# A change to a kernel

A Trainium2 kernel in raw Bass. Each change is traced through the code before it is run; then its result is given, and at the end why.

## The inputs

From the reference program:

~~~python
D_MODEL = 1024
BATCH = 1
SEQ = 512
DEPTH = 1
CTX_LEN = 256
GRID_W = 64
GDN_HEADS = 4
GDN_HEAD_DIM = 128
GDN_WIDTH = GDN_HEADS * GDN_HEAD_DIM
CONV_W = 5
CHUNK = 64
ROPE_BASE = 10000.0
NA_HEADS = 8
NA_HEAD_DIM = 64
NA_WIDTH = NA_HEADS * NA_HEAD_DIM
NA_ROWS = 8
NA_COLS = 16
MIX_WIDTH = GDN_WIDTH + NA_WIDTH
IN_COLS = 4 * GDN_WIDTH + 4 * GDN_HEADS + 3 * NA_WIDTH
N_EXPERTS = 16
CAPACITY_FACTOR = 2
D_EXPERT = 1024
EPS = 1e-6
DEPTH_2 = 2
N_META = 16
D_MIX = D_MODEL
D_POOL = D_MIX // 4
D_CONV = D_MIX // 4
D_RET = D_MIX - D_POOL - D_CONV
POOL_WINDOWS = (2, 4, 8, 16)
N_POOL_GROUPS = len(POOL_WINDOWS)
POOL_GROUP = D_POOL // N_POOL_GROUPS
CONV_WIDTH = 31
RET_HEADS = 4
RET_HEAD_DIM = D_RET // RET_HEADS
D_FF = ((8 * D_MODEL // 3 + 63) // 64) * 64
D_IN = D_POOL + 2 * D_CONV + 4 * D_RET
DEEPNORM_ALPHA = (2.0 * DEPTH_2) ** 0.25
DEEPNORM_BETA = (8.0 * DEPTH_2) ** -0.25
LN_EPS = 1e-5
_drawn_inputs = setup_inputs
def setup_inputs(seed=0):
    out = dict(first_inputs(seed))
    for name, value in second_inputs(seed + 1).items():
        if name != "x":
            out[name + "_2"] = value
    return out
def setup_inputs(seed=0):
    import zlib
    import numpy as np
    out = dict(_drawn_inputs(seed))
    spreads = {}
    factors = {'b_mod': 3.33,
     'norm_ffn': 2.715,
     'a_log': 3.447,
     'gdn_norm': 3.768,
     'na_rpb': 8.0,
     'pool_scale_2': 5.206,
     'conv_db_2': 8.0,
     'conv_ln_g_2': 6.159,
     'conv_ln_b_2': 8.0,
     'ret_gn_g_2': 5.336}
    for name, (base, spread) in spreads.items():
        noise = np.random.default_rng([zlib.crc32(name.encode()), seed]).standard_normal(out[name].shape)
        drawn = base * np.exp(spread * noise) if base else spread * noise
        out[name] = __import__('jax').numpy.asarray(drawn.astype(out[name].dtype))
    for name, factor in factors.items():
        out[name] = (out[name] * factor).astype(out[name].dtype)
    return out
~~~

## The kernel

This version passes the check below. Parts that the changes do not touch are left out, as marked.

~~~python
import numpy as np
import concourse.bass as bass
from concourse import mybir
from contextlib import ExitStack
F32 = mybir.dt.float32
F32R = mybir.dt.float32r
U32 = mybir.dt.uint32
ALU = mybir.AluOpType
ACT = mybir.ActivationFunctionType
AX = mybir.AxisListType
P = 128
D = 1024
DK = D // P
T, TC = 512, 256
TT, TCT, NT = T // P, TC // P, (T + TC) // P
HG, DH = 4, 128
HN, DN = 8, 64
GRID = 64
ROWS = T // GRID
# ... lines 20 to 23 left out
HALFP, NLEV = 64, 6
# ... lines 25 to 32 left out
L = T + NMETA
# ... lines 34 to 43 left out
RH, RD = 4, 128
# ... lines 45 to 53 left out
def table1():
# ... lines 55 to 60 left out
        for lev in range(NLEV):
# ... lines 62 to 67 left out
    row = np.floor(tok / GRID)[:, :, None] * inv
    col = (tok % GRID)[:, :, None] * inv
# ... lines 70 to 75 left out
def table2():
# ... lines 77 to 90 left out
    scale = float(RD) ** -0.5
# ... lines 92 to 105 left out
    out, at = {}, 0
# ... lines 107 to 112 left out
        self.arena, self.at, self.end, self.base = arena, start, end, base
# ... lines 114 to 125 left out
        self.nc, self.stack, self.held = nc, ExitStack(), []
# ... lines 127 to 148 left out
        PS = ctx.enter_context(nc.psum_tensor("PS", [P, 8, 512], F32))
# ... lines 150 to 163 left out
def first_block(E):
    nc, A, arena, PS, slots = (E[k] for k in ("nc", "A", "arena", "PS", "slots"))
# ... lines 166 to 170 left out
    B.at = RING * SLOT + HT_AT
    C = {k: tab[:, a:a + n] for k, (a, n) in o1.items()}
# ... lines 173 to 190 left out
    R = Map(arena, rest_at, E["TOTAL"])
# ... lines 192 to 236 left out
    def mod_biased(dve, j, bank):
        dve.wait_ge(part_ps, j + 1)
        dve.wait_ge(bias_in, 32 * (j // 4 + 1))
        nc.vector.tensor_tensor(part_of(j), PS[:, bank, :], brow[:, j % 4, :], ALU.add).then_inc(part_sb, 1)
# ... lines 241 to 248 left out
    def diagonal(dve, n, a, b):
        dve.wait_ge(sq_done, n + 1)
        nc.vector.tensor_scalar(rstd[:, a:b], ss[:, a:b], 1.0 / D, EPS, ALU.mult, ALU.add).then_inc(sq_sum, 1)
# ... lines 252 to 254 left out
        nc.vector.tensor_tensor(dg[:, a:b, :], over(C["ident"], b - a), spread(rstd[:, a:b], P), ALU.mult).then_inc(dg_sb, 1)
# ... lines 256 to 261 left out
    with nc.Block("modulate") as block:
# ... lines 263 to 281 left out
        def _(act):
# ... lines 283 to 289 left out
            def turned(u):
                t = XORD[u]
                act.wait_ge(tr_ps, 2 * u + 2)
                nc.scalar.activation(hT[:, 4:8, t * P:(t + 1) * P], PS[:, 5 + 2 * (u % 2), :].rearrange("p (a b) -> p a b", a=4),
                                     ACT.Copy).then_inc(tr_a, 1)
# ... lines 295 to 366 left out
def attention(E, V):
    nc, A, arena, PS, slots = (E[k] for k in ("nc", "A", "arena", "PS", "slots"))
    sem = V["sem"]
    used, C, hT, yT, sm = E["used"], V["C"], V["hT"], V["yT"], V["sm"]
    chunk_wait, load_chunk = V["chunk_wait"], V["load_chunk"]
    R = Map(arena, V["rest_at"], E["TOTAL"])
# ... lines 373 to 412 left out
    with nc.Block("na_project") as block:
# ... lines 414 to 476 left out
        def evacuate(eng, e, g, done):
# ... lines 478 to 485 left out
            dst = (nqT[:, m, :] if q else nkT[:, m, TC:]).rearrange("p (c r) -> p r c", r=ROWS)
# ... lines 487 to 491 left out
        def _(dve):
# ... lines 493 to 495 left out
            for g in range(len(groups)):
# ... lines 497 to 501 left out
                if second is not None:
                    dve.wait_ge(mod_ps, second - M0 + 1)
                    row = OUTROW[second // 2][:, (second % 2) * 512:(second % 2 + 1) * 512]
                    if second // 2 == 4:
                        if second == 8:
                            dve.wait_ge(nffn_in, 16)
                        nc.vector.scalar_tensor_tensor(row, PS[:, 7, :], 1.0, nffn[:, (second % 2) * 512:(second % 2 + 1) * 512],
                                                       ALU.add, ALU.mult).then_inc(mod_sb, 1)
# ... lines 510 to 547 left out
    with nc.Block("na_attend") as block:
        @block.sync
        def _(sp):
            sp.dma_start(nvs[0:64, :, :], nv[64:128, TCT:NT - 1, :]).then_inc(nvs_in, 16)
            sp.dma_start(nvs[64:128, :, :], nv[0:64, TCT + 1:NT, :]).then_inc(nvs_in, 16)
# ... lines 553 to 605 left out
        def _(dve):
            for i in range(N + LAG + 2):
                if i < N:
# ... lines 609 to 612 left out
                    for e in range(2):
                        nc.vector.tensor_tensor_reduce(out=sc[:, i % SCN, e * W:(e + 1) * W], in0=scores(i, e), in1=bias[:, i % BIASN, e * W:(e + 1) * W],
                                                       scale=-1.0, scalar=3e38, op0=ALU.add, op1=ALU.min,
# ... lines 616 to 646 left out
        def _(act):
            for i in range(N + LAG):
                if i < N:
                    for e in range(2):
# ... lines 651 to 655 left out
                        nc.scalar.activation(p, p, ACT.Exp, bias=nmx[:, x:x + 1], scale=-1.0, accum_out=rs[:, x:x + 1])
                        nc.scalar.drain().then_inc(sc_exp, 1)
                if i == 1:
                    act.wait_ge(vc_ps, 2)
                    nc.scalar.activation(nv[:, 1, :], PS[:, 7, :], ACT.Copy).then_inc(vc_a, 1)
                j = i - LAG
                if 0 <= j < N:
# ... lines 663 to 665 left out
                    nc.scalar.activation(pT[:, j % 2, W:2 * W], turned(1), ACT.Copy).then_inc(pt_a, 1)
def spread(ap, n):
    return ap.unsqueeze(2).to_broadcast([P, ap.shape[1], n])
def over(ap, h):
    return ap.unsqueeze(1).to_broadcast([ap.shape[0], h, ap.shape[1]])
def heads(ap, h=HG):
    return ap.rearrange("p (h d) -> p h d", h=h)
def delta_rule(E, V):
    nc, A, arena, PS, slots = (E[k] for k in ("nc", "A", "arena", "PS", "slots"))
    sem = PhaseSems(nc)
    used, C, hT, yT, sm = E["used"], V["C"], V["hT"], V["yT"], V["sm"]
    chunk_wait, load_chunk = V["chunk_wait"], V["load_chunk"]
    R = Map(arena, V["rest_at"], E["TOTAL"])
    ktok, qT, kT = R.take(NT, 512), R.take(HG, T), R.take(HG, NT * P)
# ... lines 680 to 684 left out
    OUTW = TC + 2 + T
# ... lines 686 to 703 left out
    tiles = {"q": list(range(TCT, NT)), "k": list(range(NT)), "v": list(range(NT))}
# ... lines 705 to 707 left out
    tri = {x: i for i, x in enumerate(trs)}
# ... lines 709 to 711 left out
    def acc_col(t):
        return t * P if t < TCT else 2 + t * P
# ... lines 714 to 716 left out
    for k, where in ([(k, EARLY) for k in ("DE", "Lm", "DX", "LT0", "XT")] + [(k, LATE) for k in ("GA", "AT0", "vb", "kbe", "kd", "qv")] +
                     [(k, X) for k in ("AT1", "LT1", "St")]):
        for d in range(2):
            B[d][k] = heads(where.take(512))
    for d in range(2):
        B[d]["GD"] = heads(sq[:, d, :])
    for d in range(2):
        for k, full in (("Xc", "DX"), ("XTc", "DX"), ("Ac", "GA")):
            at = HG * HALFP if k == "XTc" else 0
# ... lines 726 to 731 stand in the diff
    nq = 24
    eg, ed, gl, nbe = (sm[:, 620 + 48 * i:668 + 48 * i] for i in range(4))
    NS, NLEV_X = NLEV, NLEV - 1
    def quarters(ap):
        return ap[:, 0:HG * HALFP].rearrange("p (h n) -> p h n", h=HG)
    def col(x, d, t):
        return x[:, d * nq + t * HG:d * nq + t * HG + HG]
    def latent(d, s):
        return ORDER[d][s] >= TCT
# ... lines 741 to 744 left out
    (g_sb, k_sb, dm_sb, am_sb, x0_sb, de_sb, ae_sb, lt_sb, vn_sb, o_cp, l_sb, xt0_sb, a_sb, x_sb, xt_sb, at_sb, s_sb, o_add,
     ks_sb, qs_sb, r_sb, sg_sb) = ([sem(f"{x}{d}") for d in range(2)] for x in (
         "g_sb", "k_sb", "dm_sb", "am_sb", "x0_sb", "de_sb", "ae_sb", "lt_sb", "vn_sb", "o_cp", "l_sb", "xt0_sb", "a_sb",
         "x_sb", "xt_sb", "at_sb", "s_sb", "o_add", "ks_sb", "qs_sb", "r_sb", "sg_sb"))
# ... lines 749 to 756 left out
    def spread_decay(pool, s):
        for d in range(2):
# ... lines 759 to 761 left out
            nc.gpsimd.tensor_tensor(B[d]["GD"], spread(g[:, t, d * HG:d * HG + HG], P), over(C[STRICT_G[d]], HG),
                                    ALU.mult).then_inc(g_sb[d], 1)
    def mask_decay(pool, s):
        for d in range(2):
            t, b = ORDER[d][s], B[d]
            pool.wait_ge(de_sb[d], s + 1)
            nc.gpsimd.tensor_tensor(b["DE"], b["DE"], over(C[STRICT_L[d]], HG), ALU.mult)
            nc.gpsimd.drain()
            nc.gpsimd.tensor_tensor(b["DE"], b["DE"], spread(nb[:, t, d * HG:d * HG + HG], P), ALU.mult)
            nc.gpsimd.drain().then_inc(dm_sb[d], 1)
        for d in range(2):
            b = B[d]
            if latent(d, s):
                pool.wait_ge(ae_sb[d], s - 1)
                nc.gpsimd.tensor_tensor(b[f"AT{s % 2}"], b[f"AT{s % 2}"], over(C[INC[d]], HG), ALU.mult).then_inc(am_sb[d], 1)
    def first_inverse(pool, s):
        for d in range(2):
# ... lines 779 to 782 left out
            for r in HALVES:
                nc.gpsimd.drain()
                nc.gpsimd.tensor_tensor(b["Xc"][r, :, :], b["Lm"][r, :, r], over(C[f"lev{d}_0"][r, :], HG), ALU.mult)
            nc.gpsimd.drain()
            nc.gpsimd.tensor_tensor(b["Xc"], b["Xc"], over(C["half_ident"], HG), ALU.add).then_inc(x0_sb[d], 1)
    def state_keys(pe, s):
        for d in range(2):
            t = ORDER[d][s]
            pe.wait_ge(s_sb[d], s)
            if s >= 3:
                pe.wait_ge(o_cp[d], s - 2)
            for h in range(HG):
                last = nc.tensor.matmul(PS[:, 4 * d + 3, h * P:(h + 1) * P], kT[:, h, t * P:(t + 1) * P], B[d]["St"][:, h, :], start=True, stop=True)
# ... lines 796 to 802 left out
    def decay_turned(pe, s):
        for d in range(2):
            if latent(d, s):
                pe.wait_ge(de_sb[d], s + 1)
                for h in range(HG):
                    last = nc.tensor.matmul(PS[:, dbank(d, s), h * P:(h + 1) * P], B[d]["GD"][:, h, :], C[INC[d]], start=True, stop=True)
                last.then_inc(ad_ps[d], 1)
    def key_products(pe, s):
        for d in range(2):
# ... lines 812 to 816 left out
            for h in range(HG):
# ... lines 818 to 820 left out
    def turn_lower(pe, s):
        for d in range(2):
            pe.wait_ge(l_sb[d], s + 1)
            for h in range(HG):
# ... lines 825 to 830 left out
    def turned_lower(act, s):
        for d in range(2):
            act.wait_ge(lt_ps[d], s + 1)
            nc.scalar.activation(B[d][f"LT{s % 2}"], heads(PS[:, dbank(d, s), :]), ACT.Copy).then_inc(lt_sb[d], 1)
# ... lines 835 to 843 left out
            b = B[d]
            dve.wait_ge(kk_ps[d], s + 1)
            dve.wait_ge(dm_sb[d], s + 1)
            if s:
                dve.wait_ge(x0_sb[d], s)
            nc.vector.tensor_tensor(b["Lm"], heads(PS[:, dbank(d, s), :]), b["DE"], ALU.mult).then_inc(l_sb[d], 1)
    def first_inverse_turned(dve, s):
# ... lines 851 to 858 stand in the diff
            nc.vector.tensor_tensor(b["XTc"], b["XTc"], over(C["half_ident"], HG), ALU.add).then_inc(xt0_sb[d], 1)
    with nc.Block("gdn_project") as block:
        @block.sync
        def _(sp):
            for n in range(MODR + 6, W1N):
                load_chunk(sp, n)
            V["sem"].clear(sp)
        @block.gpsimd
        def _(pool):
            nc.gpsimd.memset(raw, 0.0).then_inc(pad_zero, 1)
            for c in "kq":
                for t in tiles[c]:
# ... lines 871 to 874 left out
                    src = qtok[:, t - TCT, :] if c == "q" else ktok[:, t, :]
# ... lines 876 to 882 left out
        def _(pe):
# ... lines 884 to 904 left out
            def transposes(kind, c):
                if kind == "T":
                    pe.wait_ge(silu_done, CHT * (cidx[c] + 1))
                for t in tiles[c]:
# ... lines 909 to 913 left out
                    for m in range(CHT):
                        if kind == "T":
                            src = acc[:, m, acc_col(t):acc_col(t) + P]
                        else:
                            src = (qtok[:, t - TCT, :] if c == "q" else ktok[:, t, :])[:, m * P:(m + 1) * P]
# ... lines 919 to 942 left out
            for d in range(2):
                gd = g[:, :, d * HG:d * HG + HG]
# ... lines 945 to 958 left out
        def _(act):
# ... lines 960 to 984 left out
            def evac_tr(kind, c):
                for t in tiles[c]:
# ... lines 987 to 989 left out
                    if kind == "B":
                        dst = qT[:, :, (t - TCT) * P:(t - TCT + 1) * P] if c == "q" else kT[:, :, t * P:(t + 1) * P]
                        nc.scalar.activation(dst, heads(src), ACT.Copy).then_inc(tk_sb, 1)
                    else:
                        dst = qtok[:, t - TCT, :] if c == "q" else (ktok if c == "k" else vtok)[:, t, :]
# ... lines 995 to 1006 left out
            nc.scalar.activation(abT.rearrange("p (a n) -> p a n", a=2), PS[:, 6:8, 0:384], ACT.Copy).then_inc(abt_sb, 1)
# ... lines 1008 to 1046 left out
        def _(dve):
            dve.wait_ge(small_in, 16 * 5)
            def conv(c):
                ci = cidx[c]
                lo = 2 + TC if c == "q" else 0
                for m in range(CHT):
# ... lines 1053 to 1055 left out
                    for w in range(CONV):
                        if w:
                            nc.vector.drain()
                        src, dst, k = raw[:, m, lo + w:OUTW + w], acc[:, m, lo:], convw[:, wcol[c] + m, w:w + 1]
# ... lines 1060 to 1064 left out
            def sums(c):
# ... lines 1066 to 1071 left out
                nc.vector.tensor_scalar(ssn[:, 0:4 * n], ssn[:, 0:4 * n], EPS, None, ALU.add).then_inc(nrm_ready, 1)
# ... lines 1073 to 1101 left out
            nc.vector.tensor_tensor(g, ab[:, :, 0:8], dtb.unsqueeze(1).to_broadcast([P, NT, 8]), ALU.add)
# ... lines 1103 to 1109 left out
            nc.vector.scalar_tensor_tensor(g.rearrange("p t n -> p (t n)"), g.rearrange("p t n -> p (t n)"), 0.0,
                                           t0.rearrange("p t n -> p (t n)"), ALU.max, ALU.add)
# ... lines 1112 to 1114 left out
            nc.vector.tensor_tensor(g, g, alog.unsqueeze(1).to_broadcast([P, NT, 8]), ALU.mult)
# ... lines 1116 to 1119 left out
            for d in range(2):
                nc.vector.tensor_tensor(nbe[:, d * nq:(d + 1) * nq].rearrange("p (t h) -> p t h", t=NT),
                                        eg[:, d * nq:(d + 1) * nq].rearrange("p (t h) -> p t h", t=NT),
                                        nb[:, :, d * HG:d * HG + HG], ALU.mult)
# ... lines 1124 to 1126 left out
            for d in range(2):
                near, far = FAR[d]
                nc.vector.memset(B[d]["XT"][far, :, near], 0.0)
    V["sem"].release()
    with nc.Block("delta") as block:
        @block.gpsimd
        def _(pool):
            def output_added(s):
                for d in range(2):
                    b, o = B[d], heads(o_at[ORDER[d][s] - TCT])
                    pool.wait_ge(o_cp[d], s - 1)
                    pool.wait_ge(qs_sb[d], s - 1)
                    nc.gpsimd.tensor_tensor(o, o, b["kbe"], ALU.add)
                    if s >= 4:
                        nc.gpsimd.drain()
                        nc.gpsimd.tensor_tensor(o, o, b["GD"], ALU.add)
                    nc.gpsimd.drain().then_inc(o_add[d], 1)
            pool.wait_ge(pre_ready, 1)
            for s in range(NT):
# ... lines 1146 to 1149 left out
                for d in range(2):
# ... lines 1151 to 1153 left out
                    nc.gpsimd.tensor_tensor(b["vb"], heads(vtok[:, t, :]), spread(beta[:, t, d * HG:d * HG + HG], P), ALU.mult)
                    if s + 1 < NT:
                        nc.gpsimd.tensor_tensor(b["kd"], heads(ktok[:, t, :]), spread(col(ed, d, t), P), ALU.mult)
                    nc.gpsimd.drain().then_inc(k_sb[d], 1)
                for d in range(2):
                    b = B[d]
                    if s:
                        pool.wait_ge(ks_sb[d], s)
                        nc.gpsimd.tensor_tensor(b["vb"], b["vb"], b["kbe"], ALU.add)
# ... lines 1163 to 1166 left out
                if 0 < s < NT - 1:
                    for d in range(2):
# ... lines 1169 to 1173 left out
                        nc.gpsimd.tensor_tensor(b["St"], b["St"], spread(col(gl, d, t), P), ALU.mult).then_inc(sg_sb[d], 1)
            for t in range(TT):
                nc.gpsimd.tensor_tensor(heads(gate[:, t, :]), heads(gate[:, t, :]), over(gnw, HG), ALU.mult)
# ... lines 1177 to 1180 left out
                nc.gpsimd.tensor_tensor(osq[t], heads(o_at[t]), heads(o_at[t]), ALU.mult).then_inc(fin_sq, 1)
        @block.tensor
        def _(pe):
            for s in range(NT):
                for lev in range(1, NS + 1):
                    for d in range(2):
                        b, q = B[d], 4 * d
                        if lev == 1:
                            pe.wait_ge(lt_sb[d], s + 1)
                            pe.wait_ge(x0_sb[d], s + 1)
                            if s > 2:
# ... lines 1192 to 1202 stand in the diff
                        last.then_inc(a_ps[d], 1)
                    for d in range(2):
                        t, q = ORDER[d][s], 4 * d
                        if lev == NS and latent(d, s):
                            for h in range(HG):
                                last = nc.tensor.matmul(PS[:, q + 1, h * P:(h + 1) * P], kT[:, h, t * P:(t + 1) * P],
                                                        qT[:, h, (t - TCT) * P:(t - TCT + 1) * P], start=True, stop=True)
                            last.then_inc(qk_ps[d], 1)
                    for d in range(2):
                        b, q = B[d], 4 * d
                        pe.wait_ge(a_sb[d], NS * s + lev)
                        if lev == 1:
                            pe.wait_ge(xt0_sb[d], s + 1)
                            if s:
                                pe.wait_ge(s_sb[d], s)
# ... lines 1218 to 1226 stand in the diff
                            dst = PS[:, q + 2, h * HALFP:(h + 1) * HALFP]
                            if lev < NS:
                                for r in HALVES:
                                    last = nc.tensor.matmul(dst[r, :], b["Ac"][r, h, :], b["XTc"][r, h, :], start=True, stop=True)
                            else:
                                near, far = FAR[d]
                                last = nc.tensor.matmul(dst[near, :], b["Ac"][far, h, :], b["XT"][far, h, far], start=True, stop=True)
                        last.then_inc(xt_ps[d], 1)
                    if lev == 1 and s:
                        state_keys(pe, s)
                    if s + 1 < NT:
                        if lev == 2:
                            decay(pe, s + 1)
                        elif lev == 3:
                            decay_turned(pe, s + 1)
                        elif lev == 4:
                            key_products(pe, s + 1)
                        elif lev == 5:
                            turn_lower(pe, s + 1)
                for d in range(2):
                    t, b, q = ORDER[d][s], B[d], 4 * d
                    if latent(d, s):
                        for h in range(HG):
                            last = nc.tensor.matmul(PS[:, q, h * P:(h + 1) * P], qT[:, h, (t - TCT) * P:(t - TCT + 1) * P], b["St"][:, h, :],
                                                    start=True, stop=True)
                        last.then_inc(qs_ps[d], 1)
                for d in range(2):
                    b, q = B[d], 4 * d
                    pe.wait_ge(xt_sb[d], NS * s + NS)
                    pe.wait_ge(r_sb[d], s + 1)
                    if s + 1 < NT:
                        pe.wait_ge(lt_sb[d], s + 2)
                    elif s:
                        pe.wait_ge(ks_sb[d], s)
                    for h in range(HG):
                        last = nc.tensor.matmul(PS[:, q + 3, h * P:(h + 1) * P], b["XT"][:, h, :], b["vb"][:, h, :], start=True, stop=True)
                    last.then_inc(vn_ps[d], 1)
                for d in range(2):
# ... lines 1265 to 1268 left out
                    if s + 1 < NT:
                        pe.wait_ge(k_sb[d], s + 1)
                        for h in range(HG):
                            last = nc.tensor.matmul(PS[:, q + 1, h * P:(h + 1) * P], b["kd"][:, h, :], b["qv"][:, h, :], start=True, stop=True)
                        last.then_inc(ds_ps[d], 1)
                for d in range(2):
                    b = B[d]
                    if latent(d, s):
                        for h in range(HG):
                            last = nc.tensor.matmul(PS[:, obank(d, s), h * P:(h + 1) * P], b[f"AT{s % 2}"][:, h, :], b["qv"][:, h, :],
                                                    start=True, stop=True)
                        last.then_inc(o_ps[d], 1)
            for t in (2, 3):
                for hf in range(OUTC):
                    chunk_wait(pe, W1N - OUTC + hf)
                    w = slots[(W1N - OUTC + hf) % RING1].rearrange("p (k n) -> p k n", k=DK)
                    for k in range(4, DK):
                        nc.tensor.matmul(PS[:, hf * 4 + t, :], yT[:, k, t * P:(t + 1) * P], w[:, k, :], start=(k == 4), stop=False)
            pe.wait_ge(fin_o, 1)
            for t in FORD:
                for h in range(HG):
                    last = nc.tensor.transpose(PS[:, FBANK[t], h * P:(h + 1) * P], o_at[t][:, h * P:(h + 1) * P], C["ident"])
                last.then_inc(fin_ps, 1)
        @block.scalar
        def _(act):
            for s in range(NT):
                for d in range(2 if s else 0):
# ... lines 1296 to 1299 left out
                    for h in range(HG):
                        nc.scalar.activation(b["kbe"][:, h, :], PS[:, 4 * d + 3, h * P:(h + 1) * P], ACT.Copy, scale=col(nbe, d, t)[:, h:h + 1])
                    nc.scalar.drain().then_inc(ks_sb[d], 1)
                if s + 1 < NT:
                    prepare(act, s + 1)
                for d in range(2):
                    act.wait_ge(vn_ps[d], s + 1)
                    nc.scalar.activation(B[d]["qv"], heads(PS[:, 4 * d + 3, :]), ACT.Copy).then_inc(vn_sb[d], 1)
                for d in range(2):
                    t, b, q = ORDER[d][s], B[d], 4 * d
                    if latent(d, s):
                        act.wait_ge(qs_ps[d], s - 1)
                        act.wait_ge(r_sb[d], s + 1)
                        for h in range(HG):
                            nc.scalar.activation(b["kbe"][:, h, :], PS[:, q, h * P:(h + 1) * P], ACT.Copy, scale=col(eg, d, t)[:, h:h + 1])
                        nc.scalar.drain().then_inc(qs_sb[d], 1)
                for d in range(2):
                    if latent(d, s) and s + 1 < NT:
                        act.wait_ge(o_ps[d], s - 1)
                        o = B[d]["GD"] if s >= 4 else heads(o_at[ORDER[d][s] - TCT])
                        nc.scalar.activation(o, heads(PS[:, obank(d, s), :]), ACT.Copy).then_inc(o_cp[d], 1)
            act.wait_ge(fin_ss, 1)
            nc.scalar.activation(ssn[:, 0:16], ssn[:, 0:16], ACT.Sqrt).then_inc(fin_rt, 1)
        @block.vector
        def _(dve):
            for s in range(NT):
                for lev in range(1, NS + 1):
                    for d in range(2):
                        b, q = B[d], 4 * d
                        dve.wait_ge(a_ps[d], NS * s + lev)
                        if lev < NS:
                            nc.vector.tensor_tensor(b["Ac"], quarters(PS[:, q, :]), over(C[f"lev{d}_{lev}"], HG), ALU.mult).then_inc(a_sb[d], 1)
                        else:
                            far = FAR[d][1]
                            nc.vector.tensor_copy(b["Ac"][far, :, :], quarters(PS[far, q, :])).then_inc(a_sb[d], 1)
                    if lev == NS - 1 and s + 1 < NT:
                        lower(dve, s + 1)
                    for d in range(2):
                        if lev == NS and latent(d, s):
                            dve.wait_ge(qk_ps[d], s - 1)
                            dve.wait_ge(am_sb[d], s - 1)
                            at = B[d][f"AT{s % 2}"]
                            nc.vector.tensor_tensor(at, heads(PS[:, 4 * d + 1, :]), at, ALU.mult).then_inc(at_sb[d], 1)
                    for d in range(2):
                        b, q = B[d], 4 * d
                        if lev < NS:
                            dve.wait_ge(x_ps[d], NLEV_X * s + lev)
                            nc.vector.tensor_tensor(b["Xc"], b["Xc"], quarters(PS[:, q + 1, :]), ALU.add).then_inc(x_sb[d], 1)
                        dve.wait_ge(xt_ps[d], NS * s + lev)
# ... lines 1349 to 1356 stand in the diff
                            nc.vector.tensor_copy(b["XT"][near, :, far], quarters(PS[near, q + 2, :])).then_inc(xt_sb[d], 1)
                if s + 1 < NT:
                    first_inverse_turned(dve, s + 1)
                for d in range(2):
                    t, b, q = ORDER[d][s], B[d], 4 * d
                    if s + 1 == NT:
                        o = heads(o_at[t - TCT])
                        dve.wait_ge(qs_sb[d], s - 1)
                        dve.wait_ge(o_add[1 - d], 1)
                        nc.vector.tensor_tensor(o, o, b["kbe"], ALU.add)
                        continue
                    dve.wait_ge(ds_ps[d], s + 1)
                    if s == 0:
                        nc.vector.tensor_copy(b["St"], heads(PS[:, q + 1, :])).then_inc(s_sb[d], 1)
                    else:
                        dve.wait_ge(sg_sb[d], s)
                        nc.vector.tensor_tensor(b["St"], b["St"], heads(PS[:, q + 1, :]), ALU.add).then_inc(s_sb[d], 1)
            nc.vector.drain()
            for d in range(2):
                o = heads(o_at[ORDER[d][NT - 1] - TCT])
                dve.wait_ge(o_ps[d], NT - 2)
                nc.vector.tensor_tensor(o, o, heads(PS[:, obank(d, NT - 1), :]), ALU.add).then_inc(o_add[d], 1)
# ... lines 1379 to 1391 left out
            nc.vector.tensor_scalar(ssn[:, 0:16], ssn[:, 0:16], 1.0 / DH, EPS, ALU.mult, ALU.add).then_inc(fin_ss, 1)
# ... lines 1393 to 1400 left out
            for n, t in enumerate(FORD):
# ... lines 1402 to 1404 left out
def experts(E, V):
    nc, A, arena, PS, slots = (E[k] for k in ("nc", "A", "arena", "PS", "slots"))
    sem = PhaseSems(nc)
    used, arrived, C, yT, sm = E["used"], E["arrived"], V["C"], V["yT"], V["sm"]
    GT1, A2, SH2, GT2 = V["GT1"], V["A2"], V["SH2"], V["GT2"]
    chunk_wait = V["chunk_wait"]
    R = Map(arena, V["rest_at"], E["TOTAL"])
# ... lines 1412 to 1422 left out
    S.at = V["ht_at"] + TT * NE * CAP
# ... lines 1424 to 1438 left out
    with nc.Block("route") as block:
# ... lines 1440 to 1506 left out
        def _(act):
# ... lines 1508 to 1514 left out
            def turned(n):
                t = YORD[n]
                for half in range(2):
                    act.wait_ge(ht_ps, 2 * n + half + 1)
                    nc.scalar.activation(h2T[:, half * 4:half * 4 + 4, t * P:(t + 1) * P], heads(PS[:, 4 * half + t, :]), ACT.Copy).then_inc(ht_sb, 1)
            def logits(n):
                act.wait_ge(lt_ps, n + 1)
                nc.scalar.activation(lgs[:, YORD[n], :], PS[:, YORD[n], 0:P], ACT.Copy).then_inc(lgs_sb, 1)
# ... lines 1523 to 1538 left out
        def _(dve):
# ... lines 1540 to 1550 left out
            def normed(n):
                t = YORD[n]
                dve.wait_ge(ss_done, n + 1)
                nc.vector.tensor_scalar(rstd[:, n:n + 1], ss[:, n:n + 1], 1.0 / D, EPS, ALU.mult, ALU.add).then_inc(rt, 1)
# ... lines 1555 to 1559 left out
                nc.vector.tensor_tensor(h2[:, t, :], h2[:, t, :], SH2, ALU.add).then_inc(h2_done, 1)
# ... lines 1561 to 1590 left out
            nc.vector.tensor_scalar(code[0:NE, :], work[0:NE, :], -1.0, None, ALU.add).then_inc(code_done, 1)
# ... lines 1592 to 1616 left out
    with nc.Block("experts") as block:
# ... lines 1618 to 1732 left out
        def _(act):
            def second_rows(i):
                act.wait_ge(xe_ps, 2 * i + 2)
                nc.scalar.activation(xe[:, 4:8, :].rearrange("p k n -> p (k n)"), PS[:, 1, :], ACT.Copy).then_inc(xe_a, 1)
            def pair(i, last=False):
# ... lines 1738 to 1746 left out
                nc.scalar.activation(hidT[:, 4:8, :].rearrange("p k n -> p (k n)"), PS[:, 7, :], ACT.Copy).then_inc(hd_a, 1)
# ... lines 1748 to 1762 left out
        def _(dve):
# ... lines 1764 to 1774 left out
            def combined(i, cs=range(2 * TT)):
                for c in cs:
# ... lines 1777 to 1779 left out
                    nc.vector.tensor_tensor(x, x, PS[:, c % 2, :], ALU.add).then_inc(cb_sb, 1)
# ... lines 1781 to 1805 left out
            def variance(t):
                dve.wait_ge(sq_done, t + 1)
                nc.vector.tensor_scalar(rstd[:, t:t + 1], ss[:, t:t + 1], 1.0 / D, EPS, ALU.mult, ALU.add).then_inc(va_sb, 1)
# ... lines 1809 to 1858 left out
        for _ in range(4):
# ... lines 1860 to 1862 left out
        for _ in range(2):
# ... lines 1864 to 1871 left out
def second_block(E):
    nc, A, PS, arrived = (E[k] for k in ("nc", "A", "PS", "arrived"))
# ... lines 1874 to 1879 left out
    C = {k: tab[:, a:a + n] for k, (a, n) in o2.items()}
# ... lines 1881 to 1885 left out
    B.at = -(-B.at // 8) * 8
# ... lines 1887 to 1891 left out
    B.at = -(-B.at // 8) * 8
# ... lines 1893 to 1905 left out
    qT, kT, sg, v = M3.take(RH, L), M3.take(RH, L), M3.take(RH, L), M3.take(5, 512)
# ... lines 1907 to 1913 left out
    def bank(b, h=None):
# ... lines 1915 to 1922 left out
        def __init__(self, name, per, first=0):
# ... lines 1924 to 1927 left out
        def __init__(self, name, per, first=None):
# ... lines 1929 to 1959 left out
    def quads(b, at, x, first, last, mean="mean_d"):
# ... lines 1961 to 1999 left out
    def ln_dve(dve, l, uu, evacuate):
# ... lines 2001 to 2025 left out
        nc.vector.scalar_tensor_tensor(vq, PS[:, stat_bank(l, uu) + 1, 0:QN], LN_EPS, dsq, ALU.add, ALU.subtract).then_inc(ln_e.sem, 1)
# ... lines 2027 to 2040 left out
    def ln_act(act, l, uu, gain, shift, next_split, second_split):
# ... lines 2042 to 2044 left out
        nc.scalar.activation(cq, PS[:, sb, 0:QN], ACT.Copy, scale=2.0).then_inc(ln_cs.sem, 1)
# ... lines 2046 to 2052 left out
        nc.scalar.activation(dq, PS[:, sb, 256:256 + QN], ACT.Copy).then_inc(ln_es.sem, 1)
# ... lines 2054 to 2057 left out
        for k in range(DK):
            ln_n.wait(act, l, uu, k + 1)
            if l == NL - 1 and uu == 2:
                nc.scalar.activation(hT[:, k, :], res[:, k, :], ACT.Identity, scale=gain[:, k:k + 1], bias=shift[:, k:k + 1]).then_inc(ln_f.sem, 1)
# ... lines 2062 to 2064 left out
            nc.scalar.activation(h_hi[:, k, :], res[:, k, :], ACT.Identity, scale=gain[:, k:k + 1], bias=shift[:, k:k + 1]).then_inc(ln_h.sem, 1)
            nc.scalar.activation(hT[:, k, :], res[:, k, :], ACT.Identity, scale=gain[:, k:k + 1], bias=shift[:, k:k + 1]).then_inc(ln_f.sem, 1)
# ... lines 2067 to 2073 left out
    def scale_res(act):
        nc.scalar.drain()
        for k in range(DK):
            nc.scalar.activation(res[:, k, :], hT[:, k, :], ACT.Copy, scale=ALPHA).then_inc(ah_sb.sem, 1)
# ... lines 2078 to 2085 left out
        c, at, n = PIECES[j]
        return c + (LAYC if i >= NS else 0), slots[c % RAW][:, at:at + n], w_hi[:, j % 2, 0:n], w_lo[:, j % 2, 0:n]
    def split_act(act, l, i):
        if l == NL - 1 and i >= NS:
            return
        c, raw, hi, _ = piece(i)
# ... lines 2092 to 2095 left out
        nc.scalar.activation(hi, raw, ACT.Copy).then_inc(w_h.sem, 1)
    def split_pool(pool, l, i):
        _, raw, hi, lo = piece(i)
# ... lines 2099 to 2103 left out
    def product(b, w, x, first, last, fin=False):
# ... lines 2105 to 2168 left out
    def ffn_act(act, l, w):
        i = w * S_FFN2
        fin = final(l, w)
        for g, (f0, nf) in enumerate(GROUPS):
            for f in range(f0, f0 + nf):
# ... lines 2174 to 2188 left out
                nc.scalar.activation(toks(g_hi[r, f - f0, :], fin), toks(gs[r, f % 2, :], fin), ACT.Copy).then_inc(gh_sb.sem, 1)
# ... lines 2190 to 2196 left out
    def ffn_dve(dve, l, w):
        fin = final(l, w)
        for g, (f0, nf) in enumerate(GROUPS):
# ... lines 2200 to 2211 left out
            def evacuate(m, apart=4):
# ... lines 2213 to 2215 left out
                nc.vector.scalar_tensor_tensor(toks(res[:, m, :], fin), sums(2 * (m % apart), fin), 0.5, toks(res[:, m, :], fin),
                                               ALU.mult, ALU.add).then_inc(dn_sb.sem, 1)
# ... lines 2218 to 2240 left out
    for _, _, e in units:
# ... lines 2242 to 2277 left out
        for w, (kind, t, _) in enumerate(units):
# ... lines 2279 to 2417 left out
    def mix_act(act, l):
# ... lines 2419 to 2421 left out
        for w, (kind, t, e) in enumerate(units):
# ... lines 2423 to 2427 left out
            if (kind, t) == ("g", 0):
                for x in range(2):
                    cv_sb.wait(act, l, x + 1)
                    nc.scalar.activation(halves(acc[:, x, :]), conv_acc(x), ACT.Copy).then_inc(ac_sb.sem, 1)
# ... lines 2432 to 2438 left out
            elif kind == "cb":
                for x in range(2):
                    cn_sb.wait(act, l, x + 1)
                    nc.scalar.activation(acc[:, x, :], acc[:, x, :], ACT.Silu, scale=pr["conv_g"][:, x:x + 1], bias=pr["conv_b"][:, x:x + 1]).then_inc(cs_sb.sem, 1)
# ... lines 2443 to 2445 left out
            if kind == "xp":
                nc.scalar.activation(halves(xp[:, t, 16:]), bank(b), ACT.Copy).then_inc(u_a.sem, 1)
# ... lines 2448 to 2451 left out
            elif kind == "v":
                n, c = TILES[t % 5][1], 256 * (t // 5)
                nc.scalar.activation(v[0:n, t % 5, c:c + 256], PS[0:n, b, 0:256], ACT.Copy).then_inc(u_a.sem, 1)
            elif kind == "pw":
                nc.scalar.activation(halves(u[:, t, 0:L]), bank(b), ACT.Copy).then_inc(u_a.sem, 1)
            else:
                nc.scalar.activation(halves(yp[:, t, :]), bank(b), ACT.Copy, scale=pr["pool_scale"][:, t:t + 1]).then_inc(u_a.sem, 1)
        def head_out(h):
            ro_ps.wait(act, l, h + 1)
            nc.scalar.activation(halves(qT[:, h, :]), PS[:, 4:6, 0:LH], ACT.Copy).then_inc(ro_sb.sem, 1)
        def group_square(h):
            gc_sb.wait(act, l, h + 1)
            nc.scalar.activation(sq2[h % 2], qT[:, h, :], ACT.Square).then_inc(gq_sb.sem, 1)
# ... lines 2465 to 2467 left out
        def mixed_hi(k):
            if k >= 4:
                gy_sb.wait(act, l, k - 3)
            nc.scalar.activation(y_hi[:, k, :], ymix[k], ACT.Copy).then_inc(yh_sb.sem, 1)
# ... lines 2472 to 2493 left out
    def mix_pool(pool, l):
# ... lines 2495 to 2500 left out
        for i in range(8):
            rope_s.wait(pool, l, i + 1)
            x = (kT if i % 2 else qT)[:, i // 2, :]
            nc.gpsimd.tensor_tensor(x, x, ropet[:, i % 2, :], ALU.add).then_inc(kq_sb.sem, 1)
            if i % 2:
                split_pool(pool, l, S_MIX + 5 + i // 2)
        for t in range(2):
            taken(pool, l, "xp", t)
            x, s, r = xp[:, t, :], win2[:, 0, :], win2[:, 1, :]
            src, sh, dst = x, 1, s
            for step in range(2 if t == 0 else 4):
                nc.gpsimd.tensor_tensor(dst[:, 2 * sh:], src[:, 2 * sh:], src[:, sh:544 - sh], ALU.add)
                nc.gpsimd.drain()
                src, sh, dst = dst, 2 * sh, (r if dst is s else s)
# ... lines 2515 to 2534 left out
    def mix_dve(dve, l):
# ... lines 2536 to 2578 left out
        nc.vector.tensor_scalar(mstat[2], PS[:, unit_bank("cq", 0), 0:QN], LN_EPS, None, ALU.add).then_inc(u_v.sem, 1)
# ... lines 2580 to 2598 left out
        def group_centre(h):
            gm_ps.wait(dve, l, h + 1)
            nc.vector.tensor_tensor(halves(qT[:, h, :]), halves(qT[:, h, :]), bank(GN_BANK[h]), ALU.subtract).then_inc(gc_sb.sem, 1)
        def group_eps(h):
            gv_ps.wait(dve, l, h + 1)
            nc.vector.tensor_scalar(mstat[h % 2], PS[:, GN_BANK[h], 0:QN], LN_EPS, None, ALU.add).then_inc(ge.sem, 1)
# ... lines 2605 to 2607 left out
        def group_scale(h):
            gb_ps.wait(dve, l, h + 1)
            nc.vector.tensor_tensor(halves(qT[:, h, :]), halves(qT[:, h, :]), bank(GN_BANK[h]), ALU.mult).then_inc(gz.sem, 1)
            nc.vector.drain()
            nc.vector.scalar_tensor_tensor(qT[:, h, :], qT[:, h, :], pr["gn"][:, h:h + 1], sg[:, h, :], ALU.mult, ALU.mult).then_inc(gy_sb.sem, 1)
# ... lines 2613 to 2636 left out
        def evacuate(m):
            wo_ps.wait(dve, l, m + 1)
            ah_sb.wait(dve, l, DK + m + 1)
            nc.vector.tensor_tensor(halves(res[:, m, :]), halves(res[:, m, :]), bank(OUT_BANK[m % 2]), ALU.add).then_inc(wo_sb.sem, 1)
# ... lines 2641 to 2646 left out
    def out_rows(act, t):
        act.wait_ge(fo_ps, t + 1)
        nc.scalar.activation(ot[:, t, 0:512], PS[:, t, :], ACT.Copy).then_inc(fo_a, 1)
    with nc.Block("layers") as block:
# ... lines 2651 to 2691 left out
        def _(act):
# ... lines 2693 to 2708 left out
            for t in (0, 2):
                act.wait_ge(fo_ps, TT + t + 1)
                nc.scalar.activation(ot[:, t, 512:], PS[:, 4 + t, :], ACT.Copy).then_inc(fo_a, 1)
# ... lines 2712 to 2753 left out
        at = W1N + WEN + LAYC * l
# ... lines 2755 to 2812 left out
    row = np.arange(P)[:, None] % 32
# ... lines 2814 to 2828 left out
        at = toe[:, :, NCOL * t:NCOL * (t + 1), KCOL[t]:KCOL[t] + KEYS // ROWS][:, rel]
# ... lines 2830 to 2852 left out
~~~

## The check

Each version is built for the chip and then run in the instruction-level simulator with its race detector on. The run must end, and the outputs must be finite and agree with the reference within bounds. A version can fail by a data race, a semaphore race, a deadlock, NaN or inf, wrong values, a read of memory that it has not written, or a refusal by the build. The simulator fills memory that was never written with NaN and refuses most reads of bytes that still belong to an earlier tile.

## Change 1, to the kernel above

~~~diff
--- before.py
+++ after.py
@@ -726,6 +726,9 @@
             B[d][k] = B[d][full].rearrange("p h n -> p (h n)")[:, at:at + HG * HALFP].rearrange("p (h n) -> p h n", h=HG)
     HALVES = (slice(0, HALFP), slice(HALFP, P))
     FAR = [HALVES, HALVES[::-1]]
+    PAIRS = (slice(0, 2), slice(2, HG))
+    def held(h, i):
+        return HALVES[i if h < 2 else 1 - i]
     o_at = [EARLY.take(512) for _ in range(TT)]
     ORDER = [list(range(NT)), [1, 0, 5, 4, 3, 2]]
     INC, STRICT_G, STRICT_L, BACK = ["le", "ge"], ["gt", "lt"], ["gt", "lt"], ["gt", "lt"]
@@ -851,8 +854,9 @@
         for d in range(2):
             b = B[d]
             dve.wait_ge(lt_sb[d], s + 1)
-            for r in HALVES:
-                nc.vector.tensor_tensor(b["XTc"][r, :, :], b[f"LT{s % 2}"][r, :, r], over(C[f"lev{d}_0T"][r, :], HG), ALU.mult)
+            for p in PAIRS:
+                for i, r in enumerate(HALVES):
+                    nc.vector.tensor_tensor(b["XTc"][held(p.start, i), p, :], b[f"LT{s % 2}"][r, p, r], over(C[f"lev{d}_0T"][r, :], 2), ALU.mult)
         nc.vector.drain()
         for d in range(2):
             b = B[d]
@@ -1192,11 +1196,11 @@
                                 pe.wait_ge(qs_sb[d], s - 2)
                         else:
                             pe.wait_ge(x_sb[d], NLEV_X * s + lev - 1)
-                        for h in range(HG):
+                        for h in (0, 2, 1, 3):
                             dst = PS[:, q, h * HALFP:(h + 1) * HALFP]
                             if lev < NS:
-                                for r in HALVES:
-                                    last = nc.tensor.matmul(dst[r, :], b[f"LT{s % 2}"][r, h, r], b["Xc"][r, h, :], start=True, stop=True)
+                                for i, r in enumerate(HALVES):
+                                    last = nc.tensor.matmul(dst[held(h, i), :], b[f"LT{s % 2}"][r, h, r], b["Xc"][r, h, :], start=True, stop=True)
                             else:
                                 near, far = FAR[d]
                                 last = nc.tensor.matmul(dst[far, :], b[f"LT{s % 2}"][near, h, far], b["Xc"][near, h, :], start=True, stop=True)
@@ -1218,9 +1222,10 @@
                         else:
                             pe.wait_ge(xt_sb[d], NS * s + lev - 1)
                         if lev < NS:
-                            for h in range(HG):
-                                for r in HALVES:
-                                    last = nc.tensor.matmul(PS[r, q + 1, h * HALFP:(h + 1) * HALFP], b["XTc"][r, h, :], b["Ac"][r, h, :],
+                            for h in (0, 2, 1, 3):
+                                for i, r in enumerate(HALVES):
+                                    at = held(h, i)
+                                    last = nc.tensor.matmul(PS[r, q + 1, h * HALFP:(h + 1) * HALFP], b["XTc"][at, h, :], b["Ac"][at, h, :],
                                                             start=True, stop=True)
                             last.then_inc(x_ps[d], 1)
                         for h in range(HG):
@@ -1349,8 +1354,10 @@
                         if lev < NS - 1:
                             nc.vector.tensor_tensor(b["XTc"], b["XTc"], quarters(PS[:, q + 2, :]), ALU.add).then_inc(xt_sb[d], 1)
                         elif lev < NS:
-                            for r in HALVES:
-                                nc.vector.tensor_tensor(b["XT"][r, :, r], b["XTc"][r, :, :], quarters(PS[r, q + 2, :]), ALU.add)
+                            for p in PAIRS:
+                                for i, r in enumerate(HALVES):
+                                    at = held(p.start, i)
+                                    nc.vector.tensor_tensor(b["XT"][r, p, r], b["XTc"][at, p, :], quarters(PS[at, q + 2, :])[:, p, :], ALU.add)
                             nc.vector.drain().then_inc(xt_sb[d], 1)
                         else:
                             near, far = FAR[d]
~~~

### Trace

1. The diff, hunk by hunk:
   - Hunk 1 adds `PAIRS` (heads 0-1, heads 2-3) and `held(h, i)`, which returns half i for heads 0-1 and the other half for heads 2-3.
   - Hunk 2, in `first_inverse_turned`, makes the VectorE write of `XTc` in four pieces at `held`. It reads `LT` and the `lev{d}_0T` mask at r.
   - Hunk 3 changes the A product into bank q. The head order becomes 0, 2, 1, 3 and the output partitions become `held(h, i)`.
   - Hunk 4 changes the X product into bank q+1. The head order is the same, operands are at `held`, and the output is at r.
   - Hunk 5, at level 5, copies into `XT[r, p, r]` from `XTc[at]` plus `PS[at, q + 2]`.
   - No semaphore count changes.

2. Names and shapes. `held(p.start, i)` gets 0 or 2, so it gives HALVES[i] or HALVES[1-i]. `XTc[at, p, :]` is [64, 2, 64]. `LT[r, p, r]` is [64, 2, 64]. `over(mask[r, :], 2)` is [64, 2, 64]. `quarters(PS[at, q + 2, :])[:, p, :]` takes columns 0-255 as four heads and keeps two, giving [64, 2, 64]. In the vector function `at` is also assigned at level 6 for the AT product, but each use follows its own assignment. All shapes agree.

3. Is the swapped layout carried consistently? Take head 2.
   - Level 0: `XTc[64:128, 2]` holds the low half's block and `XTc[0:64, 2]` the high half's.
   - A product, i=0: `LT[0:64, 2, 0:64]` with `Xc[0:64, 2]` goes to `PS[64:128, q]`. VectorE writes it to `Ac[64:128, 2]`.
   - X product, i=0: `XTc[64:128, 2]` and `Ac[64:128, 2]` both belong to the low half, and the output at partitions 0-63 is added to the standard `Xc`.
   - XT product, unchanged: `dst[r, :]` from `Ac[r]` and `XTc[r]` stays in the swapped place, and VectorE adds it to `XTc` there.
   - Level 5: `XT[0:64, 2, 0:64]` takes `XTc[64:128, 2]` plus `PS[64:128, q+2]`, which undoes the swap.
   - Level 6: the A product writes `dst[far]`, and `Ac[far]` meets `XT[far, h, far]`, all in standard layout.

   The algebra closes, provided the masks repeat between halves.

4. Do the masks repeat? `lev{d}_{lev}` for levels 1-5 and `half_ident` are applied at full P to swapped data. The table lines 55-67 are left out. Levels 0 to 5 lie inside each 64-row half, so a half-periodic pattern is natural, but the printed lines do not state it. Level 0 is safe regardless, since its mask is read at r together with the source.

5. VectorE operands. In hunk 2 both SBUF inputs start at r and only the output moves by 64. In hunk 5 the inputs are `XTc[at]` (SBUF) and `PS[at]` (one PSUM input), with the output at r. The Trainium skill's VectorE page describes the output quadrant separately from the input quadrants, and its two-SBUF-input hang needs inputs in different quadrants. None of these operations has that.

6. Do VectorE writes and PE reads remain ordered? `XTc` is written in four pieces and then `nc.vector.drain()` precedes the `half_ident` add, whose increment is `xt0_sb`. PE waits `xt0_sb[d] >= s+1` at level 1. In hunk 5 the drain after the four pieces carries `xt_sb`. The union of bytes equals the old union in both places, and so do `a_sb`, `x_ps` and `xt_ps`. This closes.

7. Are the new TensorE writes clear of one another? The old A loop paired row half r with output half r: rows 0-63 always wrote quadrants 0-1, and rows 64-127 always wrote quadrants 2-3. At s=0, lev=1, d=0, bank 0, the new order is:
   - h=0, i=0: rows 0-63 to partitions 0-63, columns 0-63.
   - h=0, i=1: rows 64-127 to partitions 64-127, columns 0-63.
   - h=2, i=0: rows 0-63 to partitions 64-127, columns 128-191.
   - h=2, i=1: rows 64-127 to partitions 0-63, columns 128-191.
   - h=1, i=0: rows 0-63 to partitions 0-63, and so on.

   The second and third use different row tiles and land in one bank and the same quadrants 2-3. No wait stands between them, as only `last` carries an increment. The first and fourth meet likewise in quadrants 0-1.

8. Does queue order close that? The skill's TensorE page says matmuls start and end in program order, but tiles on disjoint row groups overlap, with starts about 4 ns apart. A 64-column matmul lasts far longer. The skill's PSUM page states that writes from different row tiles of one tiling mode into one bank and quadrant collide, with an error at 4 or more fp32 columns per matmul; disjoint columns do not help, since the unit is bank by quadrant. Here each writes 64 columns. Program order therefore does not separate them, and the order 0, 2, 1, 3 places the four distinct array tiles next to each other.

9. The X product repeats it in bank q+1. For h=0, i=1 rows 64-127 write partitions 64-127; for h=2, i=0 the operands are at partitions 64-127 and write 0-63; for h=2, i=1 rows 0-63 write 64-127. So h=0 i=0 (rows 0-63 to 0-63) and h=2 i=0 (rows 64-127 to 0-63) share bank 1, quadrants 0-1, unordered. At s=5, lev=5, d=1 it is the same with banks 4 and 5. The XT product keeps r to r and has no such pair; at level 6 each of the two products uses one row tile per direction.

10. `has_written`: each product is one `start=True, stop=True` matmul, so clearing another head's bits changes no sum. No accumulation fault arises.

11. Weighing. Layout, shapes, drains and counts close, with the mask rows unseen. The collision between row tiles in bank q is present from the first A product on every step, before any value reaches an output. The remaining doubt is whether the detector treats PE matmuls on different row tiles as ordered by their queue. The forecast is a PSUM bank conflict in the A product at s=0, level 1.

Verdict before the run: it fails with a data race (chance of passing: 35 in 100).

### Result

The version failed with a data race.

~~~text
PsumBankConflict: PSUM bank conflict (core 0): PE WRITE(PS) and the earlier PE WRITE(PS) both use PSUM bank 0, partitions 64-95, and nothing orders them: the earlier instruction is PE instruction #976 and engine PE is only synchronized with PE instructions through #974. PSUM collision: two Tensor Engine matmuls from different row tiles (stationary operands at SBUF partitions 64 and 0, tiling mode 64x64) write the same PSUM bank quadrant (partitions 64-127 and 64-127) without ordering. The PE array runs different row tiles of one tiling mode concurrently; on trn2 this is NRT error 1004 (PSUM_COLLISION) at 4 or more fp32 columns per matmul and silently wrong sums at 1-2 columns.
Prior Instruction I-3049 :  PE Matmult out=[dt.float32@PS_set+262144:[[4096, 64], [1, 64]]] in=[dt.float32@arena_49_set+3417856:[[53100, 64], [1, 64]], dt.float32@arena_49_set+3418944:[[53100, 64], [1, 64]]] start_tensor_calc=True stop_tensor_calc=True tile_size=(64, 64) tile_position=(64, 64) 
Current Instruction I-3050 :  PE Matmult out=[dt.float32@PS_set+262272:[[4096, 64], [1, 64]]] in=[dt.float32@arena_49_set+19584:[[53100, 64], [1, 64]], dt.float32@arena_49_set+20736:[[53100, 64], [1, 64]]] start_tensor_calc=True stop_tensor_calc=True tile_size=(64, 64) tile_position=(0, 64) 
~~~

## Trying a fix

Steps 7 and 8 found this fault. Instruction #976 is head 0 from the stationary operand at partition 64. The current one is head 2 from partition 0. Both write bank 0, partitions 64-127. Step 9 names the same slip in bank q+1. Each head pair needs its own bank, with waits that keep both banks free.

~~~diff
--- before.py
+++ after.py
@@ -1193,4 +1193,6 @@
                             pe.wait_ge(lt_sb[d], s + 1)
                             pe.wait_ge(x0_sb[d], s + 1)
+                            if s:
+                                pe.wait_ge(s_sb[d], s)
                             if s > 2:
                                 pe.wait_ge(qs_sb[d], s - 2)
@@ -1198,5 +1200,5 @@
                             pe.wait_ge(x_sb[d], NLEV_X * s + lev - 1)
                         for h in (0, 2, 1, 3):
-                            dst = PS[:, q, h * HALFP:(h + 1) * HALFP]
+                            dst = PS[:, q + (h // 2 if lev < NS else 0), h * HALFP:(h + 1) * HALFP]
                             if lev < NS:
                                 for i, r in enumerate(HALVES):
@@ -1226,5 +1228,5 @@
                                 for i, r in enumerate(HALVES):
                                     at = held(h, i)
-                                    last = nc.tensor.matmul(PS[r, q + 1, h * HALFP:(h + 1) * HALFP], b["XTc"][at, h, :], b["Ac"][at, h, :],
+                                    last = nc.tensor.matmul(PS[r, q + h // 2, h * HALFP:(h + 1) * HALFP], b["XTc"][at, h, :], b["Ac"][at, h, :],
                                                             start=True, stop=True)
                             last.then_inc(x_ps[d], 1)
@@ -1334,5 +1336,8 @@
                         dve.wait_ge(a_ps[d], NS * s + lev)
                         if lev < NS:
-                            nc.vector.tensor_tensor(b["Ac"], quarters(PS[:, q, :]), over(C[f"lev{d}_{lev}"], HG), ALU.mult).then_inc(a_sb[d], 1)
+                            for p in PAIRS:
+                                nc.vector.tensor_tensor(b["Ac"][:, p, :], quarters(PS[:, q + p.start // 2, :])[:, p, :],
+                                                        over(C[f"lev{d}_{lev}"], 2), ALU.mult)
+                            nc.vector.drain().then_inc(a_sb[d], 1)
                         else:
                             far = FAR[d][1]
@@ -1350,5 +1355,7 @@
                         if lev < NS:
                             dve.wait_ge(x_ps[d], NLEV_X * s + lev)
-                            nc.vector.tensor_tensor(b["Xc"], b["Xc"], quarters(PS[:, q + 1, :]), ALU.add).then_inc(x_sb[d], 1)
+                            for p in PAIRS:
+                                nc.vector.tensor_tensor(b["Xc"][:, p, :], b["Xc"][:, p, :], quarters(PS[:, q + p.start // 2, :])[:, p, :], ALU.add)
+                            nc.vector.drain().then_inc(x_sb[d], 1)
                         dve.wait_ge(xt_ps[d], NS * s + lev)
                         if lev < NS - 1:
~~~

Heads 0-1 now use bank q and heads 2-3 bank q+1 in both products, so each bank quadrant sees one row tile per batch. The a_sb and x_sb waits free both banks between products. At level 1 the added s_sb wait frees bank q+1 from the state product, and VectorE raises it before its next a_ps wait, so no cycle appears. Increment counts stay. Left-out bank choices and masks that may not repeat between halves are the remaining risks. Chance of passing: 83 in 100.

The patched version passed the check.

The pass confirms that separate banks for the head pairs and the level-1 `s_sb` wait leave no reported conflict, and it supports repeating masks; the patched version was not run on a chip. The patch cures the fault and keeps the mixed tiles. It gives up the overlap of level 1's A product with the `St` update, and in both the `Ac` mask product and the `Xc` add of levels 1-5 one VectorE instruction becomes two plus a drain. The split between banks q and q+1 holds at levels 1-5 only; at level 6 the A product keeps all four heads in bank q, where one direction's matmuls all use one row tile. Separate banks are one way to part the row tiles; a completion wait between the clashing matmuls would also order them. The later `s_sb` wait is now redundant.

## Why change 1 failed

The deciding rule, from the Trainium skill's PSUM page, is that matmuls from different row tiles of one tiling mode must not write one bank and quadrant unordered. Before the change, levels 1-5 kept each row half on its own output half. Level 6 crossed the halves, but only after the `x_sb` or `xt_sb` wait.

A chip would be harmed: the PSUM page measured error 1004 at 4 or more columns, and these write 64.

The trace in hindsight. Steps 7 and 8 decided it.

Step 7 is false in "rows 0-63 always wrote quadrants 0-1" and its twin for rows 64-127. At level 6 the old loop wrote `dst[far, :]` from `near`: rows 0-63 into 64-127 for d=0, rows 64-127 into 0-63 for d=1.

Step 9's X product conflict is a second fault of the same kind. The failing run stopped before it, and the patched version lacks it.

Step 4 rested on left-out table lines. The patched version still applies the `lev{d}_{lev}` masks and `half_ident` to swapped data at full P and passes, which supports the step. Step 11's doubt about queue order is settled by the message.

To carry over. When a change moves the outputs of matmuls that use only part of the array's rows, or changes their order, list the row tile and the bank and quadrant of every matmul between two waits. Queue order does not protect two row tiles of one tiling mode that write one bank and quadrant, even in disjoint columns.
